# A change to a kernel

A Trainium2 kernel in Tile. Each change is traced through the code before it is run; then its result is given, and at the end why.

## The inputs

From the reference program:

~~~python
D_MODEL = 2048
BATCH = 1
SEQ = 256
DEPTH = 1
N_META = 16
LEAD = 128
N_PAD = LEAD - N_META
MIX_WIDTH = D_MODEL
ATTN_HEADS = 8
ATTN_QK_DIM = 64
ATTN_V_DIM = 2 * ATTN_QK_DIM
ATTN_WIDTH = ATTN_HEADS * ATTN_V_DIM
DN_HEADS = 8
DN_DK = 128
DN_DV = 128
DN_WIDTH = DN_HEADS * DN_DV
CONV_K = 4
CHUNK = 64
Q_BLOCK = 128
FFN_HIDDEN = -(-8 * D_MODEL // (3 * 256)) * 256
EPS = 1e-6
NEG = -1e30
A_Q = ATTN_HEADS * 2 * ATTN_QK_DIM
A_K = ATTN_HEADS * 2 * ATTN_QK_DIM
A_V = ATTN_WIDTH
D_Q = DN_HEADS * DN_DK
D_K = DN_HEADS * DN_DK
D_V = DN_WIDTH
D_Z = DN_WIDTH
D_B = DN_HEADS
D_A = DN_HEADS
COL_SIZES = (A_Q, A_K, A_V, D_Q, D_K, D_V, D_Z, D_B, D_A)
SPLITS = tuple(int(s) for s in np.cumsum(COL_SIZES)[:-1])
IN_COLS = int(sum(COL_SIZES))
CONV_CH = D_Q + D_K + D_V
kernel_name = "hymba_diffattn_gdn_alibi_meta"
_drawn_inputs = setup_inputs
def setup_inputs(seed: int = 0) -> dict:
    key = jax.random.key(seed)
    ks = jax.random.split(key, 20)
    f32 = jnp.float32
    def normal(k, shape, scale):
        return jax.random.normal(k, shape, f32) * scale
    def gain(k, shape):
        return 1.0 + 0.02 * jax.random.normal(k, shape, f32)
    dt = jnp.exp(jax.random.uniform(ks[13], (DEPTH, DN_HEADS), f32,
                                    math.log(1e-3), math.log(1e-1)))
    return {
        "x": normal(ks[0], (BATCH, SEQ, D_MODEL), 1.0),
        "meta_tokens": normal(ks[1], (N_META, D_MODEL), 1.0),
        "attn_norm_w": gain(ks[2], (DEPTH, D_MODEL)),
        "w_in": normal(ks[3], (DEPTH, D_MODEL, IN_COLS), D_MODEL ** -0.5),
        "q_norm_w": gain(ks[4], (DEPTH, ATTN_QK_DIM)),
        "k_norm_w": gain(ks[5], (DEPTH, ATTN_QK_DIM)),
        "lambda_q1": normal(ks[6], (DEPTH, ATTN_QK_DIM), 0.1),
        "lambda_k1": normal(ks[7], (DEPTH, ATTN_QK_DIM), 0.1),
        "lambda_q2": normal(ks[8], (DEPTH, ATTN_QK_DIM), 0.1),
        "lambda_k2": normal(ks[9], (DEPTH, ATTN_QK_DIM), 0.1),
        "subln_w": gain(ks[10], (DEPTH, ATTN_V_DIM)),
        "conv_w": normal(ks[11], (DEPTH, CONV_CH, CONV_K), CONV_K ** -0.5),
        "a_log": jnp.log(jax.random.uniform(ks[12], (DEPTH, DN_HEADS), f32, 1.0, 16.0)),
        "dt_bias": dt + jnp.log(-jnp.expm1(-dt)),
        "o_norm_w": gain(ks[14], (DEPTH, DN_DV)),
        "w_out": normal(ks[15], (DEPTH, MIX_WIDTH, D_MODEL), MIX_WIDTH ** -0.5),
        "ffn_norm_w": gain(ks[16], (DEPTH, D_MODEL)),
        "w_gate": normal(ks[17], (DEPTH, D_MODEL, FFN_HIDDEN), D_MODEL ** -0.5),
        "w_up": normal(ks[18], (DEPTH, D_MODEL, FFN_HIDDEN), D_MODEL ** -0.5),
        "w_down": normal(ks[19], (DEPTH, FFN_HIDDEN, D_MODEL), FFN_HIDDEN ** -0.5),
    }
def setup_inputs(seed=0):
    import zlib
    import numpy as np
    out = dict(_drawn_inputs(seed))
    spreads = {}
    factors = {'q_norm_w': 6.302,
     'k_norm_w': 5.383,
     'lambda_q1': 4.22,
     'lambda_k2': 8.0,
     'subln_w': 4.808,
     'o_norm_w': 7.491,
     'ffn_norm_w': 4.589}
    for name, (base, spread) in spreads.items():
        noise = np.random.default_rng([zlib.crc32(name.encode()), seed]).standard_normal(out[name].shape)
        drawn = base * np.exp(spread * noise) if base else spread * noise
        out[name] = __import__('jax').numpy.asarray(drawn.astype(out[name].dtype))
    for name, factor in factors.items():
        out[name] = (out[name] * factor).astype(out[name].dtype)
    return out
~~~

## The kernel

This version passes the check below. Parts that the changes do not touch are left out, as marked.

~~~python
import math
import numpy as np
import concourse.bass as bass
import concourse.tile as tile
from concourse import mybir
F32 = mybir.dt.float32
F32R = mybir.dt.float32r
AF = mybir.ActivationFunctionType
ALU = mybir.AluOpType
AX = mybir.AxisListType
PSUM = bass.MemoryType.PSUM
P = 128
D = 2048
KT = D // P
META = 16
SEQ = 256
T = META + SEQ
FFN = 5632
H = 8
EPS = 1e-6
LAMBDA_INIT = 0.8 - 0.6 * math.exp(-0.3 * 0)
NCH = FFN // 512
WBA = 16
PLANE = 8 * (16 * P + 16)
NK = (META + P, T)
KC = (0, 72, 144, T)
R1, R2 = 12, 10
WR, WS = 4, 4
WS2 = 2
WHOLE = 8
SEVEN = (2, 4, 6)
PER_STEP = 2
SLOT = 4
WARM = 14
ET = mybir.EngineType
PINNED = {ET.Activation, ET.SP}
C_AQ, C_AK, C_AV, C_DQ, C_DK, C_DV, C_DZ = (1024 * i for i in range(7))
CM = ["ident", "tri_i", "tri_s", "ones", "off16", "bd32",
      "blk", "tri_b", "blk64", "mod16"]
CMI = {n: i for i, n in enumerate(CM)}
def const_masks():
    r = np.arange(P)
    row, col = r[:, None], r[None, :]
    m = {
        "ident": row == col,
        "tri_i": row <= col,
        "tri_s": row > col,
        "ones": row >= 0,
        "blk": row // META == col // META,
        "tri_b": (row // META == col // META) & (row <= col),
        "blk64": row // 64 == col // 64,
        "off16": (row // 32 == col // 32) & (row % 32 < 16) & (col % 32 >= 16),
        "bd32": row // 32 == col // 32,
        "mod16": row % META == col % META,
    }
    m = {k: np.broadcast_to(v, (P, P)).astype(np.float32) for k, v in m.items()}
    return np.ascontiguousarray(np.stack([m[n] for n in CM], axis=1))
def const_dist():
    i = np.arange(P)[:, None]
    out = []
    for qb, nk in ((0, META + P), (1, T)):
        j = np.arange(nk - META)[None, :]
        d = (j - (i + P * qb)).astype(np.float32)
        d = np.where(j <= i + P * qb, d, np.float32(-1e30))
        out.append(np.concatenate([np.zeros((P, META), np.float32), d], axis=1))
    return np.ascontiguousarray(np.concatenate(out, axis=1).astype(np.float32))
PAR = {}
_o = 0
# ... lines 69 to 74 left out
NPAR = _o
class Ring:
    def __init__(self, pool, tag, bufs, words, slot=None):
        self.pool, self.tag, self.bufs, self.words = pool, tag, bufs, words
        self.live, self.n = 0, 0
        self.slot = slot or (lambda: True)
    def now(self, shape=None):
        assert self.live < self.bufs, self.tag
        self.live += 1
        self.n += 1
        t = self.pool.tile([P, self.words], F32, tag=self.tag, bufs=self.bufs, name=f"{self.tag}_{self.n}")
        if shape is None:
            return t
        n = math.prod(shape)
        t = t[:, 0:n]
        if len(shape) == 2:
            t = t.rearrange("p (a b) -> p a b", b=shape[1])
        return t
    def get(self, *shape):
        ok = lambda: self.live < self.bufs and self.slot()
        while not ok():
            yield ok
        return self.now(shape or None)
    def free(self, n=1):
        self.live -= n
class Tasks:
    def __init__(self, per_step):
        self.list, self.t, self.per_step = [], 0, per_step
    def spawn(self, gen, delay=1, urgent=False):
        item = [self.t + delay, gen]
        if urgent:
            i = sum(1 for x in self.list if len(x) == 3)
            self.list.insert(i, item + [1])
        else:
            self.list.append(item)
    def slot(self):
        return self.t % SLOT == 0
    def step(self):
        self.t += 1
        left = 3 * self.per_step if self.slot() else self.per_step
        for item in list(self.list):
            if left == 0:
                break
            w = item[0]
            if callable(w):
                if not w():
                    continue
            elif w > self.t:
                continue
            try:
                r = next(item[1])
                item[0] = r if callable(r) else self.t + r
            except StopIteration:
                self.list.remove(item)
            left -= 1
    def until(self, cond):
        n = 0
        while not cond():
            self.step()
            n += 1
            assert n < 10000, "side work cannot go on"
def layer(tc, xT, aw, x, w_in, w_ba, w_out, w_gate, w_up, w_down, cmask, dist, par, out):
    nc = tc.nc
    V, S, G, PE = nc.vector, nc.scalar, nc.gpsimd, nc.tensor
    def pool(name, bufs=1, space=None):
        cm = tc.tile_pool(name=name, bufs=bufs, **({"space": space} if space else {}))
        return cm, cm.__enter__()
    def bc_last(ap, n):
        return ap.unsqueeze(2).broadcast_to([ap.shape[0], ap.shape[1], n])
    def bc_mid(ap, n):
        return ap.unsqueeze(1).broadcast_to([ap.shape[0], n, ap.shape[1]])
    cm_const, const = pool("const")
    cm_w, wp = pool("wp")
    cm_mm, mmp = pool("mm", 4, PSUM)
    cm_aux, auxp = pool("aux", 4, PSUM)
    cm_big, bigp = pool("big", 4)
    cm_keep, keep = pool("keep")
    cm_d, dpool = pool("dram", 1, bass.MemoryType.DRAM)
    cm_work, wk = pool("work")
    mm = Ring(mmp, "mm", 4, 512)
    tasks = Tasks(PER_STEP)
# ... lines 156 to 162 left out
    def act_table(want):
        if act_set[0] != want:
            S.preload_act_table_set(want)
            act_set[0] = want
    def act(out_, in_, func, **kw):
        act_table("silu_and_others" if func == AF.Silu else "natural_log_exp_and_others")
        S.activation(out_, in_, func, **kw)
    def mark(k, n=1):
        done[k] = done.get(k, 0) + n
    def at_least(k, n):
        return lambda: done.get(k, 0) >= n
    win_v = w_in.rearrange("(kt p) c -> p kt c", p=P)
    wout_v = w_out.rearrange("(kt p) c -> p kt c", p=P)
    wg_v = w_gate.rearrange("(kt p) c -> p kt c", p=P)
    wu_v = w_up.rearrange("(kt p) c -> p kt c", p=P)
    wd_v = w_down.rearrange("(kt p) c -> p kt c", p=P)
    order = []
    CH_IN = []
    for col in (C_DK, C_DV, C_DQ, C_DZ):
        CH_IN += [col + 256 * g for g in range(4)]
    for g in range(4):
        CH_IN += [c + 256 * g for c in (C_AK, C_AQ, C_AV)]
    for i, col in enumerate(CH_IN):
        order += [(win_v[:, 4 * q:4 * q + 4, col:col + 256], 4, 256) for q in range(4)]
    KT_OUT = list(range(H, KT)) + list(range(H))
    for c0 in (0, 2):
        for half in (KT_OUT[:H], KT_OUT[H:]):
            for c in (c0, c0 + 1):
                order += [(wout_v[:, k:k + 2, 512 * c:512 * (c + 1)], 2, 512) for k in half[::2]]
    def w_tile(wv, q, c):
        return wv[:, 2 * q:2 * q + 2, 512 * c:512 * (c + 1)], 2, 512
    for wv in (wg_v, wu_v):
        order += [w_tile(wv, q, 0) for q in range(KT // 2)]
    forms = [("w", i) for i in range(len(order))]
    for c in range(1, NCH):
        for q in range(KT // 2):
            i = len(order)
            order += [w_tile(wv, q, c) for wv in (wg_v, wu_v)]
            forms += [("w", i), ("w", i + 1)] if q not in SEVEN else [("g", i), ("u", i), ("t", i), ("s", i)]
    i = len(order)
    for c in range(4):
        order += [w_tile(wd_v, q, c) for q in range(FFN // P // 2)]
    forms += [("w", j) for j in range(i, len(order))]
    raws, ready, sums_ = {}, {}, {}
    pos = [0, 0, 0, 0]
    more = []
    def load_to(n, parts=1, eng=nc.sync):
        while pos[0] < min(n, len(order)):
            src, a, b = order[pos[0]]
            raw = wp.tile([P, a, b], F32, tag="raw", bufs=WR, name=f"raw{pos[0]}")
            for i in range(0, a, a // parts):
                eng.dma_start(out=raw[:, i:i + a // parts], in_=src[:, i:i + a // parts])
            raws[pos[0]] = raw
            pos[0] += 1
    def split(raw, n, a, b, parts=1, rows=slice(0, None)):
        k = n % (WS + WS2) if more else 0
        if k < WS:
            hi, lo = (wp.tile([P, a, b], F32R, tag=t, bufs=WS, name=f"{t}{n}") for t in ("hi", "lo"))
        else:
            hi, lo = (more[0].tile([P, a, b], F32R, tag=f"{t}2", bufs=WS2, name=f"{t}{n}") for t in ("hi", "lo"))
        for j in range(0, a, a // parts):
            js = slice(j, j + a // parts) if parts > 1 else rows
            S.copy(hi[:, js], raw[:, js])
            V.tensor_tensor(lo[:, js], raw[:, js], hi[:, js], ALU.subtract)
        return hi, lo
    def split_to(n, parts=1):
        while pos[1] < min(n, len(forms)):
            m = pos[1]
            kind, i = forms[m]
            load_to(i + (1 if kind in "wg" else 2))
            src, a, b = order[i]
            if kind in "wg":
                ready[m] = split(raws[i], m, a, b, parts)
                if kind == "w":
                    raws.pop(i)
                    pos[3] += 1
            elif kind == "u":
                g, u = raws[i], raws[i + 1]
                sums_["t"] = more[0].tile([P, 2, 512], F32, tag="sum", bufs=2, name=f"t{i}")
                V.tensor_tensor(sums_["t"][:, 0], u[:, 0], g[:, 0], ALU.subtract)
                V.tensor_tensor(sums_["t"][:, 1], u[:, 1], u[:, 0], ALU.subtract)
                ready[m] = split(u, m, a, b, rows=slice(1, 2))
            elif kind == "t":
                g, u, t = raws.pop(i), raws.pop(i + 1), sums_["t"]
                sums_["s"] = s = more[0].tile([P, 2, 512], F32, tag="sum", bufs=2, name=f"s{i}")
# ... lines 248 to 250 left out
                ready[m] = split(t, m, a, b)
            else:
                ready[m] = split(sums_["s"], m, a, b)
            pos[1] += 1
    def next_w():
        i = pos[2]
        pos[2] += 1
        split_to(i + WS + (WS2 if more else 0))
        load_to(pos[3] + WR - 1)
        return ready.pop(i)
    XCUT = (0, 1, 2, 4, 6, 8, 10, 12, 14, 16)
    xr = [bigp.tile([P, 8, T], F32, tag="big", name=f"xr{i}") for i in range(2)]
    aw_sb = const.tile([P, KT], F32, name="aw_sb")
    nc.sync.dma_start(out=xr[0][:, 0:1, :], in_=xT[:, 0:1, :])
    nc.sync.dma_start(out=aw_sb, in_=aw)
    load_to(1, 2, S)
    act_table("natural_log_exp_and_others")
    zero = wk.tile([P, 512], mybir.dt.bfloat16, name="zero")
    V.memset(zero, 0.0)
    ps = aux.now()
    for _ in range(WARM):
        PE.matmul(ps, zero[:, 0:P], zero, start=True, stop=True)
    aux.free()
    for i, (k0, k1) in enumerate(zip(XCUT, XCUT[1:])):
        if i:
            nc.sync.dma_start(out=xr[k0 // 8][:, k0 % 8:k0 % 8 + k1 - k0, :], in_=xT[:, k0:k1, :])
        if i in (3, 5, 7):
            load_to((i + 1) // 2)
    wba_raw = wk.tile([P, KT, WBA], F32, name="wba_raw")
    ident = const.tile([P, P], F32, name="ident")
    cmsk = wk.tile([P, len(CM) - 1, P], F32, name="cmsk")
    par_sb = const.tile([P, NPAR], F32, name="par_sb")
    dist_sb = wk.tile([P, META + P + T], F32, name="dist_sb")
    def pr(n):
        a, b = PAR[n]
        return par_sb[:, a:b]
    def mk(n):
        return cmsk[:, CMI[n] - 1, :]
    eps_t = const.tile([P, 1], F32, name="eps_t")
    V.memset(eps_t, EPS)
    def rsqrt_fine(dst, src, scale, a):
        t = small(src.shape[1])
        V.tensor_scalar(a, src, scale, EPS, ALU.mult, ALU.add)
        act(dst, a, AF.Ln)
        act(dst, dst, AF.Exp, scale=-0.5)
        V.tensor_tensor(t, a, dst, ALU.mult)
        V.tensor_tensor(t, t, dst, ALU.mult)
        V.tensor_scalar(t, t, -0.5, 1.5, ALU.mult, ALU.add)
        V.tensor_tensor(dst, dst, t, ALU.mult)
    def small(n):
        smalls[0] += 1
        return const.tile([P, 17], F32, tag="small", bufs=6, name=f"small{smalls[0]}")[:, 0:n]
    smalls = [0]
    def rsqrt(dst, src, scale, power=-0.5):
        act(dst, src, AF.Ln, bias=eps_t[0:src.shape[0]], scale=scale)
        act(dst, dst, AF.Exp, scale=power)
    sqs = []
    def square(i):
        sq = r2.now([2, T])
        S.activation(sq, xr[i // 4][:, 2 * (i % 4):2 * (i % 4) + 2, :], AF.Square)
        sqs.append(sq)
        if i:
            V.tensor_tensor(sqs[0], sqs[0], sq, ALU.add)
            r2.free()
    xh = keep.tile([P, KT, T], F32R, tag="xa", bufs=2, name="xh")
    xl = keep.tile([P, KT, T], F32R, tag="xa", bufs=2, name="xl")
    for k in range(KT):
        src, w = xr[k // 8][:, k % 8, :], aw_sb[:, k:k + 1]
        S.activation(xh[:, k, :], src, AF.Copy, scale=w)
        V.scalar_tensor_tensor(xl[:, k, :], src, w, xh[:, k, :], ALU.mult, ALU.subtract)
        if k == 0:
            split_to(1, 2)
            load_to(5)
            for dst, src in ((wba_raw, w_ba), (ident, cmask[:, 0, :]), (cmsk, cmask[:, 1:]), (par_sb, par)):
                nc.sync.dma_start(out=dst, in_=src)
        elif k in (4, 8, 12):
            split_to(k // 4 + 1, 2)
# ... lines 328 to 330 left out
    rbc = wk.tile([P, T], F32, name="rbc")
# ... lines 332 to 338 left out
        ps = yield from aux.get()
# ... lines 340 to 353 left out
    ga = const.tile([P, 17], F32, name="ga")
    gb = const.tile([P, 17], F32, name="gb")
    gah = const.tile([P, 17], F32, name="gah")
    gal = const.tile([P, 17], F32, name="gal")
    eg = const.tile([P, 49], F32, name="eg")
    e_gc, e_gl, e_rem = eg[:, 0:16], eg[:, 16:32], eg[:, 32:49]
    ne_gc = const.tile([P, 16], F32, name="ne_gc")
    nlam = const.tile([P, 1], F32, name="nlam")
    wqk = const.tile([P, 1], F32, name="wqk")
    def gates():
        wba = wk.tile([P, KT, 2 * WBA], F32, name="wba")
# ... lines 365 to 386 left out
        bam = const.tile([META, WBA], F32, name="bam")
        bat = const.tile([P, 2, WBA], F32, name="bat")
# ... lines 389 to 397 left out
        sel = const.tile([P, 2, 8], F32, name="sel")
# ... lines 399 to 403 left out
        t0 = const.tile([P, 17], F32, name="t0")
        t1 = const.tile([P, 17], F32, name="t1")
# ... lines 406 to 409 left out
        lam2 = const.tile([P, 2], F32, name="lam2")
        lt = const.tile([P, 64], F32, name="lt")
# ... lines 412 to 454 left out
    DT = [None] * 5
# ... lines 456 to 463 left out
        ps = yield from aux.get(m, P)
# ... lines 465 to 474 left out
    blk64 = wk.tile([P, P], F32R, name="blk64r")
    V.tensor_copy(blk64, mk("blk64"))
    tri_s = wk.tile([P, P], F32R, name="tri_sr")
    V.tensor_copy(tri_s, mk("tri_s"))
    cwv = pr("conv_w").rearrange("p (c j) -> p c j", j=4)
    def conv_task(which, base, h, ps, t0):
        def run():
# ... lines 482 to 501 left out
            if qkv[which] is None:
                qkv[which] = keep.tile([P, H, T], F32, tag=f"{which}_c", name=f"{which}_c")
# ... lines 504 to 508 left out
    ksq = const.tile([P, 17], F32, name="ksq")
    c1 = const.tile([P, 17], F32, name="c1")
    c2 = const.tile([P, 17], F32, name="c2")
    rq = const.tile([P, 16], F32, name="rq")
    rq2 = const.tile([P, 16], F32, name="rq2")
    kP = wk.tile([P, H, META], F32, name="kP")
# ... lines 515 to 517 left out
        ps = yield from aux.get(4, P)
# ... lines 519 to 530 left out
    def k_scalars():
        yield at_least("gates", 1)
        ssk = const.tile([P, 17], F32, name="ssk")
# ... lines 534 to 540 left out
        ps = yield from aux.get(P)
        PE.transpose(ps, kPf, ident)
        yield 1
        ktm["m"] = wk.tile([P, P], F32, name="ktm_m")
# ... lines 545 to 555 left out
    def q_scalars():
        ssk = const.tile([P, 16], F32, name="ssq")
        for g in range(2):
            yield at_least(f"q{g}", 4)
            yield 3
            for n in range(2):
                yield from sums("q", g, n, ssk)
        yield at_least("z", 8)
        rsqrt_fine(rq, ssk, 1.0, small(16))
        V.tensor_scalar(rq, rq, 128.0 ** -0.5, None, ALU.mult)
        V.tensor_tensor(rq2, rq, rq, ALU.mult)
        mark("rq")
    def expand(dst, src, m, w, mask=None):
        c = P // w
        d = dst.rearrange("p h (c k) -> p h c k", k=w)
        s_ = src.unsqueeze(2).broadcast_to([P, m, c, w])
        mk_ = mask.rearrange("p (c k) -> p c k", k=w).unsqueeze(1).broadcast_to([P, m, c, w])
        V.tensor_tensor(d, s_, mk_, ALU.mult)
    big = {}
    def big_tile(n):
        if n not in big:
            big[n] = bigp.tile([P, 17, P], F32, tag="big", name=n)
        return big[n]
    def inverses(n):
# ... lines 580 to 584 left out
        d = dpool.tile([m, PLANE], F32, tag=f"d{n}", name=f"d{n}")
# ... lines 586 to 602 left out
        e = dpool.tile([q, 256], F32, tag=f"e{n}", name=f"e{n}")
# ... lines 604 to 680 left out
        ps = yield from aux.get(8, 64)
# ... lines 682 to 689 left out
    state = wk.tile([P, H, P], F32, tag="state", name="state")
    def meta_block():
# ... lines 692 to 696 left out
        ps = yield from aux.get(1, P)
# ... lines 698 to 708 left out
        c2m = const.tile([P, 8], F32, name="c2m")
        V.tensor_scalar(c2m, pr("hmask"), c2[:, 16:17], None, ALU.mult)
        yield 1
        ps = yield from aux.get(1, P)
# ... lines 713 to 725 left out
        ps = yield from aux.get(1, P)
# ... lines 727 to 742 left out
    def unit(g, n):
# ... lines 744 to 746 left out
        cs = slice(8 * n + 4 * g, 8 * n + 4 * g + 4)
# ... lines 748 to 754 left out
        ps = yield from aux.get(4, P)
# ... lines 756 to 767 left out
        ps = yield from aux.get(4, P)
# ... lines 769 to 779 left out
        ps = yield from aux.get(4, P)
# ... lines 781 to 788 left out
        ps = yield from aux.get(4, P)
# ... lines 790 to 796 left out
        ps = yield from aux.get(4, P)
# ... lines 798 to 804 left out
        ps = yield from aux.get(4, P)
# ... lines 806 to 822 left out
        ps = yield from aux.get(4, P)
# ... lines 824 to 831 left out
        so = const.tile([P, 4], F32, name=f"so{u}")
# ... lines 833 to 844 left out
        ps = yield from aux.get(4, P)
# ... lines 846 to 853 left out
        for part in ("hi", "lo"):
            if ("d", part) not in mixT:
                mixT["d", part] = bigp.tile([P, H, SEQ], F32R, tag="big", name=f"mix_d_{part}")
        hi, lo = (mixT["d", p][:, 4 * g:4 * g + 4, P * n:P * (n + 1)] for p in ("hi", "lo"))
# ... lines 858 to 862 left out
    sz = wk.tile([P, H, SEQ], F32, tag="sz", name="sz")
    def z_task(h, ps):
        yield at_least("rbc", 1)
        z = yield from r1.get(SEQ)
        V.tensor_tensor(z, ps[:, 0:SEQ], rbc[:, META:T], ALU.mult)
        mm.free()
        yield 1
        act(sz[:, h, :], z, AF.Silu)
        r1.free()
        mark("z")
# ... lines 873 to 892 left out
        hi, lo = hl[:, 0:n], hl[:, T:T + n]
# ... lines 894 to 906 left out
    def ak_task(h, ps):
        k = yield from r1.get(T)
        V.tensor_tensor(k, ps[:, 0:T], rbc, ALU.mult)
        mm.free()
        yield 1
        rk = yield from qk_norm(k, T)
        V.scalar_tensor_tensor(k, k, wqk, rk, ALU.mult, ALU.mult)
        r1.free()
        att["k", h] = k
        mark(f"att{h}")
    def aq_task(h, ps):
        q = yield from r1.get(SEQ)
        V.tensor_tensor(q, ps[:, 0:SEQ], rbc[:, META:T], ALU.mult)
        mm.free()
        yield 1
        rq_ = yield from qk_norm(q, SEQ)
        V.tensor_tensor(q, q, rq_, ALU.mult)
        r1.free()
        att["q", h] = q
        mark(f"att{h}")
        tasks.spawn(attention(h))
    def attention(h):
# ... lines 929 to 945 left out
        sm = const.tile([P, 16], F32, tag="asm", bufs=4, name=f"asm{h}")
# ... lines 947 to 1010 left out
        for part in ("hi", "lo"):
            if ("a", part) not in mixT:
                mixT["a", part] = bigp.tile([P, H, SEQ], F32R, tag="big", name=f"mix_a_{part}")
        hi, lo = mixT["a", "hi"][:, h, :], mixT["a", "lo"][:, h, :]
# ... lines 1015 to 1018 left out
    def proj(t0):
        tasks.until(lambda: mm.live <= 2)
        acc = [mm.now(), mm.now()]
        n = T - t0
        for q in range(4):
            hi, lo = next_w()
            for k in range(4):
                kt = 4 * q + k
                for c in range(2):
                    cs = slice(c * P, (c + 1) * P)
                    for i, (a, b) in enumerate(((hi, xh), (hi, xl), (lo, xh))):
                        PE.matmul(acc[c][:, 0:n], a[:, k, cs], b[:, kt, t0:T],
                                  start=(kt == 0 and i == 0), stop=(kt == KT - 1 and i == 2))
                tasks.step()
        return acc
    def after(acc, make):
        for i in range(2):
            tasks.spawn(make(i, acc[i]), urgent=True)
    tasks.spawn(input_rms(), delay=5)
    tasks.spawn(gates(), delay=10)
    tasks.spawn(k_scalars())
    tasks.spawn(meta_block())
    for n in range(2):
        for g in range(2):
            tasks.spawn(unit(g, n))
        tasks.spawn(inverses(n))
    for g in range(4):
        after(proj(0), lambda i, ps: conv_task("k", 8, 2 * g + i, ps, 0))
    for g in range(4):
        after(proj(0), lambda i, ps: conv_task("v", 16, 2 * g + i, ps, 0))
    tasks.spawn(q_scalars())
    for g in range(4):
        after(proj(META - 4), lambda i, ps: conv_task("q", 0, 2 * g + i, ps, META - 4))
    nc.sync.dma_start(out=dist_sb, in_=dist)
    for g in range(4):
        after(proj(META), lambda i, ps: z_task(2 * g + i, ps))
    for g in range(4):
        after(proj(0), lambda i, ps: ak_task(2 * g + i, ps))
        after(proj(META), lambda i, ps: aq_task(2 * g + i, ps))
        after(proj(0), lambda i, ps: av_task(2 * g + i, ps))
    def stream(kts, lhs, need=None, acc=None, last=True, ring=mm):
        first = acc is None
        if first:
            tasks.until(lambda: ring.live <= 2)
            acc = [ring.now(), ring.now()]
        for i, kt in enumerate(kts):
            if i % 2 == 0:
                hi, lo = next_w()
            if need:
                tasks.until(need(kt))
            for b in range(2):
                ah, al = lhs(kt, b)
                for j, (l, r) in enumerate(((ah, hi), (ah, lo), (al, hi))):
                    PE.matmul(acc[b], l, r[:, i % 2, :], start=(first and i == 0 and j == 0),
                              stop=(last and i == len(kts) - 1 and j == 2))
            tasks.step()
            tasks.step()
        return acc
    def lhs_mix(kt, b):
        n, k = ("a", kt) if kt < H else ("d", kt - H)
        return tuple(mixT[n, p][:, k, P * b:P * (b + 1)] for p in ("hi", "lo"))
    def need_mix(kt):
        return at_least("mix_a", kt + 1) if kt < H else at_least("mix_d", 4)
    tasks.until(at_least("chain", 4))
    x1 = [keep.tile([P, D], F32, tag=t, name=f"x1_{t}") for t in ("k_c", "q_c")]
    for b in range(2):
        nc.sync.dma_start(out=x1[b], in_=x[P * b:P * (b + 1), :])
    uh = keep.tile([P, KT, SEQ], F32R, tag="xa", bufs=2, name="uh")
    ul = keep.tile([P, KT, SEQ], F32R, tag="xa", bufs=2, name="ul")
    s2 = const.tile([P, 2, 4], F32, name="s2")
    rr = const.tile([P, 2], F32, name="rr")
    def out_task(c, b, ps):
        cs = slice(512 * c, 512 * (c + 1))
        V.tensor_tensor(x1[b][:, cs], x1[b][:, cs], ps, ALU.add)
        mm.free()
        yield 1
# ... lines 1095 to 1098 left out
        u = yield from r2.get(4, P)
        ks_ = slice(4 * c, 4 * c + 4)
        bs = slice(P * b, P * (b + 1))
        V.tensor_tensor(u, pst, bc_last(pr("ffn_w")[:, ks_], P), ALU.mult)
        aux.free()
        yield 1
        S.copy(uh[:, ks_, bs], u)
        V.tensor_tensor(ul[:, ks_, bs], u, uh[:, ks_, bs], ALU.subtract)
        mark(f"u{c}")
        yield 2
        S.activation(u.rearrange("p a b -> p (a b)"), x1[b][:, cs], AF.Square, accum_out=s2[:, b, c:c + 1])
        r2.free()
        mark("u")
    for c0 in (0, 2):
        accs = [stream(KT_OUT[:H], lhs_mix, need_mix, last=False) for _ in range(2)]
        for i in range(2):
            stream(KT_OUT[H:], lhs_mix, need_mix, acc=accs[i])
            for b in range(2):
                tasks.spawn(out_task(c0 + i, b, accs[i][b]), urgent=True)
    hT = {}
    fpool = []
    def lhs_u(kt, b):
        return uh[:, kt, P * b:P * (b + 1)], ul[:, kt, P * b:P * (b + 1)]
    def need_u(kt):
        return at_least(f"u{kt // 4}", 2)
    def ffn_rms():
        yield at_least("u", 8)
        ss = small(2)
        V.tensor_reduce(ss, s2, AX.X, ALU.add)
        rsqrt_fine(rr, ss, 1.0 / D, ss)
        mark("rr")
    rings = mm, aux
    x1d = dpool.tile([2, P, D], F32, tag="x1", name="x1d")
    def to_hT(c, b, h_):
        ring = rings[c % 2]
        pst = yield from ring.get(4, P)
        for j in range(4):
            PE.transpose(pst[:, j, :], h_[:, P * j:P * (j + 1)], ident)
        fpool[1].free()
        yield 1
        if c not in hT:
            n = f"hT{c}"
            if c < 4:
                hT[c] = bigp.tile([P, 2, 4, SEQ], F32R, tag="big", name=n)
            elif c < 7:
                hT[c] = keep.tile([P, 2, 4, SEQ], F32R, tag=("v_c", "k_c", "q_c")[c - 4], name=n)
            elif c < WHOLE:
                hT[c] = fpool[0].tile([P, 2, 4, SEQ], F32R, tag=n, name=n)
            else:
                hT[c] = fpool[0].tile([P, 4, SEQ], F32, tag=n, name=n)
        bs = slice(P * b, P * (b + 1))
        if c < WHOLE:
            S.copy(hT[c][:, 0, :, bs], pst)
            V.tensor_tensor(hT[c][:, 1, :, bs], pst, hT[c][:, 0, :, bs], ALU.subtract)
        else:
            S.copy(hT[c][:, :, bs], pst)
        ring.free()
        mark(f"hT{c}")
    def ffn_task(c, b, pg, pu):
        g_ = yield from fpool[1].get(512)
        act(g_, pg, AF.Silu, scale=rr[:, b:b + 1])
        mm.free()
        yield at_least(f"up{c}", 1)
        yield 1
        ps = pu[b]
        V.scalar_tensor_tensor(g_, ps, rr[:, b:b + 1], g_, ALU.mult, ALU.mult)
        mm.free()
        yield 2
        yield from to_hT(c, b, g_)
    sides = {}
    def side_forms(q):
        v = yield from fpool[1].get(2, SEQ)
        w = yield from fpool[1].get(4, P)
        k = slice(2 * q, 2 * q + 2)
        V.tensor_tensor(v, uh[:, k, :], ul[:, k, :], ALU.add)
        a11, a21, a12, a22 = v[:, 0, 0:P], v[:, 0, P:SEQ], v[:, 1, 0:P], v[:, 1, P:SEQ]
        V.tensor_tensor(w[:, 0], a21, a22, ALU.add)
        V.tensor_tensor(w[:, 1], w[:, 0], a11, ALU.subtract)
        V.tensor_tensor(w[:, 2], a11, a21, ALU.subtract)
        V.tensor_tensor(w[:, 3], a12, w[:, 1], ALU.subtract)
        yield 2
        sh, sl = (fpool[0].tile([P, 3, P], F32R, tag=f"{n}{q}", name=f"{n}{q}") for n in ("sh", "sl"))
        h1, l1 = uh[:, 2 * q, P:SEQ], ul[:, 2 * q, P:SEQ]
        S.copy(h1, w[:, 0])
        S.copy(sh, w[:, 1:4])
        yield 1
        V.tensor_tensor(l1, w[:, 0], h1, ALU.subtract)
        V.tensor_tensor(sl, w[:, 1:4], sh, ALU.subtract)
        fpool[1].free(2)
        sides[q] = [(h1, l1)] + [(sh[:, i], sl[:, i]) for i in range(3)]
        mark(f"side{q}")
    def mid_task(c, y, t):
        ring = rings[(c + 1) % 2]
        for _ in range(4):
            t.append((yield from fpool[1].get(512)))
        s1, w12, u3, w22 = t
        S.copy(s1, y[0])
        yield 1
        V.tensor_tensor(w12, y[1], s1, ALU.add)
        V.tensor_tensor(u3, y[2], w12, ALU.add)
        V.tensor_tensor(w22, y[3], u3, ALU.add)
        V.tensor_tensor(w12, y[3], w12, ALU.add)
        ring.free(4)
        mark(f"mid{c}")
    def end_task(c, b, x, t):
        ring = rings[c % 2]
        yield at_least(f"mid{c}", 1)
        g_, h_ = t[2 * b], t[2 * b + 1]
        r_ = rr[:, b:b + 1]
        V.tensor_tensor(g_, x[b], g_, ALU.add)
        ring.free()
        act(g_, g_, AF.Silu, scale=r_)
        yield at_least(f"up{c}", 1)
        yield 1
        V.tensor_tensor(h_, x[2 + b], h_, ALU.add)
        ring.free()
        V.scalar_tensor_tensor(h_, h_, r_, g_, ALU.mult, ALU.mult)
        fpool[1].free()
        yield 10
        yield from to_hT(c, b, h_)
    def chunk(c):
        ring, other = rings[c % 2], rings[(c + 1) % 2]
        tasks.until(lambda: ring.live == 0)
        x = [ring.now() for _ in range(4)]
        y, t = [], []
        n = KT // 2 - len(SEVEN)
        left = {("x", i): 3 * (2 * n + (len(SEVEN) if i < 3 else 0)) for i in range(4)}
        left.update({("y", i): 3 * len(SEVEN) for i in range(4)})
        todo = dict(left)
        def product(bank, a, w):
            for l, r in ((a[0], w[0]), (a[0], w[1]), (a[1], w[0])):
                first, todo[bank] = todo[bank] == left[bank], todo[bank] - 1
                PE.matmul((x if bank[0] == "x" else y)[bank[1]], l, r, start=first, stop=todo[bank] == 0)
        for q in range(KT // 2):
            k = 2 * q
            if q not in SEVEN:
                for col in range(2):
                    hi, lo = next_w()
                    for i in range(2):
                        for b in range(2):
                            product(("x", 2 * col + b), lhs_u(k + i, b), (hi[:, i], lo[:, i]))
                            tasks.step()
                    if q == KT // 2 - 1 and col == 0:
                        for b in range(2):
                            tasks.spawn(end_task(c, b, x, t), urgent=True)
                continue
            if not y:
                tasks.until(lambda: other.live == 0)
                y += [other.now() for _ in range(4)]
            tasks.until(at_least(f"side{q}", 1))
            s1, s2_, s3, s4 = sides[q]
            plan = (((("y", 0), lhs_u(k, 0), 0), (("x", 0), lhs_u(k + 1, 0), 1)), ((("x", 2), s4, 1),),
                    ((("y", 3), s1, 0), (("y", 2), s3, 1)), ((("y", 1), s2_, 0), (("x", 1), lhs_u(k + 1, 1), 1)))
            for part in plan:
                hi, lo = next_w()
                for bank, a, i in part:
                    product(bank, a, (hi[:, i], lo[:, i]))
                    tasks.step()
            if q == SEVEN[-1]:
                tasks.spawn(mid_task(c, y, t), urgent=True)
        mark(f"up{c}")
    def keep_x1():
        yield at_least("u", 8)
        for b in range(2):
            nc.sync.dma_start(out=x1d[b], in_=x1[b])
    tasks.spawn(ffn_rms())
    tasks.spawn(keep_x1())
    pg = stream(range(KT), lhs_u, need_u)
    tasks.until(lambda: not tasks.list)
    cm_work.__exit__(None, None, None)
    cm_f, fp = pool("ffn")
    fpool[:] = [fp, Ring(fp, "gact", 4, 512)]
    more.append(fp)
    pu = []
    for b in range(2):
        tasks.spawn(ffn_task(0, b, pg[b], pu), urgent=True)
    pu += stream(range(KT - 4), lhs_u, last=False)
    for q in SEVEN:
        tasks.spawn(side_forms(q))
    stream(range(KT - 4, KT), lhs_u, acc=pu)
    mark("up0")
    for c in range(1, NCH):
        chunk(c)
    def whole(c):
        yield at_least(f"hT{c}", 2)
        h = hT[c]
        if c < NCH - 1:
            if "hl" not in hT:
                hT["hl"] = keep.tile([P, NCH - 1 - WHOLE, 2, 4, SEQ], F32R, tag="xa", bufs=2, name="hT_hl")
            hi, lo = (hT["hl"][:, c - WHOLE, i] for i in range(2))
        else:
            hi, lo = (fpool[0].tile([P, 4, SEQ], F32R, tag="sum", bufs=2, name=f"hT_{n}") for n in ("hi", "lo"))
        S.copy(hi, h)
        yield 1
        V.tensor_tensor(lo, h, hi, ALU.subtract)
        hT[c] = hi, lo
        mark(f"hT{c}")
    x1n = []
    def fetch_x1():
        x1n.append(keep.tile([P, 2, D], F32, tag="xa", bufs=2, name="x1n"))
        for b in range(2):
            nc.sync.dma_start(out=x1n[0][:, b], in_=x1d[b])
        yield 1
    def lhs_h(kt, b):
        t = hT[kt // 4]
        bs = slice(P * b, P * (b + 1))
        if kt // 4 < WHOLE:
            return tuple(t[:, i, kt % 4, bs] for i in range(2))
        return tuple(t[i][:, kt % 4, bs] for i in range(2))
    def need_h(kt):
        return at_least(f"hT{kt // 4}", 2 if kt // 4 < WHOLE else 3)
    def down_task(c, b, ps, ring):
        parts = 1 if c < 3 else 2
        w = 512 // parts
        for i in range(parts):
            cs = slice(512 * c + w * i, 512 * c + w * (i + 1))
            V.tensor_tensor(x1n[0][:, b, cs], x1n[0][:, b, cs], ps[:, w * i:w * (i + 1)], ALU.add)
            nc.sync.dma_start(out=out[P * b:P * (b + 1), cs], in_=x1n[0][:, b, cs])
        ring.free()
        yield 1
    for c in range(WHOLE, NCH):
        tasks.spawn(whole(c), delay=8)
    tasks.spawn(fetch_x1(), delay=16)
    for c in range(4):
        ring = rings[(c + 1) % 2]
        acc = stream(range(FFN // P), lhs_h, need_h, ring=ring)
        for b in range(2):
            tasks.spawn(down_task(c, b, acc[b], ring), urgent=True)
    tasks.until(lambda: not tasks.list)
    cm_order.__exit__(None, None, None)
    for cm in (cm_f, cm_d, cm_keep, cm_big, cm_aux, cm_mm, cm_w, cm_const):
        cm.__exit__(None, None, None)
_ORDER = ["xT", "aw", "x", "w_in", "w_ba", "w_out", "w_gate", "w_up", "w_down", "cmask", "dist", "par"]
def lay_out(inp):
    f = {k: np.asarray(v) for k, v in inp.items()}
    x, meta = f["x"][0], f["meta_tokens"]
    xn = np.concatenate([meta, x], axis=0)
# ... lines 1336 to 1339 left out
    cols = {
        "ffn_w": f["ffn_norm_w"][0].reshape(KT, P).T,
        "conv_w": f["conv_w"][0].reshape(24, P, 4).transpose(1, 0, 2).reshape(P, 96),
        "qn": np.tile(f["q_norm_w"][0], 2)[:, None],
        "kn": np.tile(f["k_norm_w"][0], 2)[:, None],
# ... lines 1345 to 1351 left out
    for n, k in (("dtb", "dt_bias"), ("alog", "a_log")):
        v = f[k][0]
        cols[n] = np.concatenate([np.broadcast_to(np.tile(v, 2), (P, 16)), np.repeat(v, META)[:, None]], axis=1)
# ... lines 1355 to 1357 left out
    a = {
        "xT": xn.T.reshape(KT, P, T).transpose(1, 0, 2),
        "aw": f["attn_norm_w"][0].reshape(KT, P).T,
        "x": x,
        "w_in": w_in,
        "w_ba": wba.reshape(KT, P, WBA).transpose(1, 0, 2),
        "w_out": f["w_out"][0],
        "w_gate": f["w_gate"][0],
# ... lines 1366 to 1370 left out
    }
    return {k: np.ascontiguousarray(a[k]) for k in _ORDER}
def kernel(**inputs):
    import concourse.bacc as bacc
# ... lines 1375 to 1377 left out
    for name, a in lay_out(inputs).items():
        arrays[f"in_{name}_dram"] = a
        args.append(nc.dram_tensor(f"in_{name}_dram", a.shape, mybir.dt.from_np(a.dtype), kind="ExternalInput").ap())
    args.append(nc.dram_tensor("out_0_dram", (SEQ, D), F32, kind="ExternalOutput").ap())
    with tile.TileContext(nc) as tc:
        layer(tc, *args)
    r = run_bass_kernel_spmd(nc, [arrays], core_ids=[0])
    return r.results[0]["out_0_dram"].reshape(1, SEQ, D)
~~~

## The check

Each version is built for the chip and then run in the instruction-level simulator with its race detector on. The run must end, and the outputs must be finite and agree with the reference within bounds. A version can fail by a data race, a semaphore race, a deadlock, NaN or inf, wrong values, a read of memory that it has not written, or a refusal by the build. The simulator fills memory that was never written with NaN and refuses most reads of bytes that still belong to an earlier tile. Tile gives a tile its slot at its first write; tiles of one tag take their slots in the order in which the code first writes them, while other ready work may be reordered; a deadlock over slots is found when the kernel is built.

## Change 1, to the kernel above

~~~diff
--- before.py
+++ after.py
@@ -28,7 +28,8 @@
 WR, WS = 4, 4
 WS2 = 2
 WHOLE = 8
-SEVEN = (2, 4, 6)
+SEVEN = (2, 5)
+DSEVEN = (5, 7, 9, 11, 13, 15)
 PER_STEP = 2
 SLOT = 4
 WARM = 14
@@ -199,10 +200,11 @@
             i = len(order)
             order += [w_tile(wv, q, c) for wv in (wg_v, wu_v)]
             forms += [("w", i), ("w", i + 1)] if q not in SEVEN else [("g", i), ("u", i), ("t", i), ("s", i)]
-    i = len(order)
-    for c in range(4):
-        order += [w_tile(wd_v, q, c) for q in range(FFN // P // 2)]
-    forms += [("w", j) for j in range(i, len(order))]
+    for c in (0, 2):
+        for q in range(FFN // P // 2):
+            i = len(order)
+            order += [w_tile(wd_v, q, c + j) for j in range(2)]
+            forms += [("w", i), ("w", i + 1)] if q not in DSEVEN else [("g", i), ("u", i), ("t", i), ("s", i)]
     raws, ready, sums_ = {}, {}, {}
     pos = [0, 0, 0, 0]
     more = []
@@ -1166,27 +1168,27 @@
         yield 2
         yield from to_hT(c, b, g_)
     sides = {}
-    def side_forms(q):
+    def side_forms(key, h, l, sh, sl):
         v = yield from fpool[1].get(2, SEQ)
         w = yield from fpool[1].get(4, P)
-        k = slice(2 * q, 2 * q + 2)
-        V.tensor_tensor(v, uh[:, k, :], ul[:, k, :], ALU.add)
+        V.tensor_tensor(v, h, l, ALU.add)
         a11, a21, a12, a22 = v[:, 0, 0:P], v[:, 0, P:SEQ], v[:, 1, 0:P], v[:, 1, P:SEQ]
         V.tensor_tensor(w[:, 0], a21, a22, ALU.add)
         V.tensor_tensor(w[:, 1], w[:, 0], a11, ALU.subtract)
         V.tensor_tensor(w[:, 2], a11, a21, ALU.subtract)
         V.tensor_tensor(w[:, 3], a12, w[:, 1], ALU.subtract)
         yield 2
-        sh, sl = (fpool[0].tile([P, 3, P], F32R, tag=f"{n}{q}", name=f"{n}{q}") for n in ("sh", "sl"))
-        h1, l1 = uh[:, 2 * q, P:SEQ], ul[:, 2 * q, P:SEQ]
+        h1, l1 = h[:, 0, P:SEQ], l[:, 0, P:SEQ]
         S.copy(h1, w[:, 0])
         S.copy(sh, w[:, 1:4])
         yield 1
         V.tensor_tensor(l1, w[:, 0], h1, ALU.subtract)
         V.tensor_tensor(sl, w[:, 1:4], sh, ALU.subtract)
         fpool[1].free(2)
-        sides[q] = [(h1, l1)] + [(sh[:, i], sl[:, i]) for i in range(3)]
-        mark(f"side{q}")
+        sides[key] = [(h1, l1)] + [(sh[:, i], sl[:, i]) for i in range(3)]
+        mark(f"side{key}")
+    def side_tiles(i):
+        return [fpool[0].tile([P, 3, P], F32R, tag=f"{n}{i}", name=f"{n}{i}") for n in ("sh", "sl")]
     def mid_task(c, y, t):
         ring = rings[(c + 1) % 2]
         for _ in range(4):
@@ -1216,46 +1218,54 @@
         fpool[1].free()
         yield 10
         yield from to_hT(c, b, h_)
-    def chunk(c):
+    def block(c, name, nq, seven, lhs, need, mid, end):
         ring, other = rings[c % 2], rings[(c + 1) % 2]
         tasks.until(lambda: ring.live == 0)
         x = [ring.now() for _ in range(4)]
-        y, t = [], []
-        n = KT // 2 - len(SEVEN)
-        left = {("x", i): 3 * (2 * n + (len(SEVEN) if i < 3 else 0)) for i in range(4)}
-        left.update({("y", i): 3 * len(SEVEN) for i in range(4)})
+        y = []
+        n = nq - len(seven)
+        left = {("x", i): 3 * (2 * n + (len(seven) if i < 3 else 0)) for i in range(4)}
+        left.update({("y", i): 3 * len(seven) for i in range(4)})
         todo = dict(left)
         def product(bank, a, w):
             for l, r in ((a[0], w[0]), (a[0], w[1]), (a[1], w[0])):
                 first, todo[bank] = todo[bank] == left[bank], todo[bank] - 1
                 PE.matmul((x if bank[0] == "x" else y)[bank[1]], l, r, start=first, stop=todo[bank] == 0)
-        for q in range(KT // 2):
+        for q in range(nq):
             k = 2 * q
-            if q not in SEVEN:
+            if need:
+                tasks.until(need(k))
+            if q not in seven:
                 for col in range(2):
                     hi, lo = next_w()
                     for i in range(2):
                         for b in range(2):
-                            product(("x", 2 * col + b), lhs_u(k + i, b), (hi[:, i], lo[:, i]))
+                            product(("x", 2 * col + b), lhs(k + i, b), (hi[:, i], lo[:, i]))
                             tasks.step()
-                    if q == KT // 2 - 1 and col == 0:
-                        for b in range(2):
-                            tasks.spawn(end_task(c, b, x, t), urgent=True)
+                    if q == nq - 1:
+                        end(col, x)
                 continue
             if not y:
                 tasks.until(lambda: other.live == 0)
                 y += [other.now() for _ in range(4)]
-            tasks.until(at_least(f"side{q}", 1))
-            s1, s2_, s3, s4 = sides[q]
-            plan = (((("y", 0), lhs_u(k, 0), 0), (("x", 0), lhs_u(k + 1, 0), 1)), ((("x", 2), s4, 1),),
-                    ((("y", 3), s1, 0), (("y", 2), s3, 1)), ((("y", 1), s2_, 0), (("x", 1), lhs_u(k + 1, 1), 1)))
+            tasks.until(at_least(f"side{(name, q)}", 1))
+            s1, s2_, s3, s4 = sides[name, q]
+            plan = (((("y", 0), lhs(k, 0), 0), (("x", 0), lhs(k + 1, 0), 1)), ((("x", 2), s4, 1),),
+                    ((("y", 3), s1, 0), (("y", 2), s3, 1)), ((("y", 1), s2_, 0), (("x", 1), lhs(k + 1, 1), 1)))
             for part in plan:
                 hi, lo = next_w()
                 for bank, a, i in part:
                     product(bank, a, (hi[:, i], lo[:, i]))
                     tasks.step()
-            if q == SEVEN[-1]:
-                tasks.spawn(mid_task(c, y, t), urgent=True)
+            if q == seven[-1]:
+                mid(y)
+    def chunk(c):
+        t = []
+        def end(col, x):
+            if col == 0:
+                for b in range(2):
+                    tasks.spawn(end_task(c, b, x, t), urgent=True)
+        block(c, "u", KT // 2, SEVEN, lhs_u, None, lambda y: tasks.spawn(mid_task(c, y, t), urgent=True), end)
         mark(f"up{c}")
     def keep_x1():
         yield at_least("u", 8)
@@ -1273,8 +1283,9 @@
     for b in range(2):
         tasks.spawn(ffn_task(0, b, pg[b], pu), urgent=True)
     pu += stream(range(KT - 4), lhs_u, last=False)
-    for q in SEVEN:
-        tasks.spawn(side_forms(q))
+    for i, q in enumerate(SEVEN):
+        k = slice(2 * q, 2 * q + 2)
+        tasks.spawn(side_forms(("u", q), uh[:, k, :], ul[:, k, :], *side_tiles(i)))
     stream(range(KT - 4, KT), lhs_u, acc=pu)
     mark("up0")
     for c in range(1, NCH):
@@ -1287,18 +1298,25 @@
                 hT["hl"] = keep.tile([P, NCH - 1 - WHOLE, 2, 4, SEQ], F32R, tag="xa", bufs=2, name="hT_hl")
             hi, lo = (hT["hl"][:, c - WHOLE, i] for i in range(2))
         else:
-            hi, lo = (fpool[0].tile([P, 4, SEQ], F32R, tag="sum", bufs=2, name=f"hT_{n}") for n in ("hi", "lo"))
+            hi, lo = (rest[:, 4 * SEQ * i:4 * SEQ * (i + 1)].rearrange("p (a b) -> p a b", b=SEQ)
+                      for i in range(2))
         S.copy(hi, h)
         yield 1
         V.tensor_tensor(lo, h, hi, ALU.subtract)
         hT[c] = hi, lo
         mark(f"hT{c}")
-    x1n = []
-    def fetch_x1():
-        x1n.append(keep.tile([P, 2, D], F32, tag="xa", bufs=2, name="x1n"))
-        for b in range(2):
-            nc.sync.dma_start(out=x1n[0][:, b], in_=x1d[b])
-        yield 1
+    x1n = {}
+    rest = keep.tile([P, 8 * SEQ + 18 * P], F32R, tag="xa", bufs=2, name="rest")
+    def fetch_x1(p):
+        for j in range(2):
+            n = f"hT{WHOLE + j}"
+            if p == 0:
+                yield at_least(n, 3)
+            x1n[p, j] = t = fpool[0].tile([P, 2, 512], F32, tag=n, name=f"x1_{p}{j}")
+            for b in range(2):
+                cs = slice(1024 * p + 512 * j, 1024 * p + 512 * (j + 1))
+                nc.sync.dma_start(out=t[:, b], in_=x1d[b][:, cs])
+        mark("x1n")
     def lhs_h(kt, b):
         t = hT[kt // 4]
         bs = slice(P * b, P * (b + 1))
@@ -1307,23 +1325,60 @@
         return tuple(t[i][:, kt % 4, bs] for i in range(2))
     def need_h(kt):
         return at_least(f"hT{kt // 4}", 2 if kt // 4 < WHOLE else 3)
-    def down_task(c, b, ps, ring):
-        parts = 1 if c < 3 else 2
+    def down_mid(p, y):
+        yield at_least("x1n", p + 1)
+        ring = rings[(NCH + p + 1) % 2]
+        s1 = yield from fpool[1].get(512)
+        u2 = yield from fpool[1].get(512)
+        u3 = yield from fpool[1].get(512)
+        S.copy(s1, y[0])
+        yield 1
+        V.tensor_tensor(u2, y[1], s1, ALU.add)
+        V.tensor_tensor(u3, y[2], u2, ALU.add)
+        for b, c, t in ((0, 1, y[3]), (1, 1, y[3]), (0, 1, u2), (1, 1, u3), (0, 0, s1), (1, 0, u3)):
+            r_ = x1n[p, c][:, b]
+            V.tensor_tensor(r_, r_, t, ALU.add)
+        ring.free(4)
+        fpool[1].free(3)
+        mark("mid_d")
+    def down_end(p, b, c, ps):
+        yield at_least("mid_d", p + 1)
+        parts = 1 if (p, c) != (1, 1) else 2
         w = 512 // parts
         for i in range(parts):
-            cs = slice(512 * c + w * i, 512 * c + w * (i + 1))
-            V.tensor_tensor(x1n[0][:, b, cs], x1n[0][:, b, cs], ps[:, w * i:w * (i + 1)], ALU.add)
-            nc.sync.dma_start(out=out[P * b:P * (b + 1), cs], in_=x1n[0][:, b, cs])
-        ring.free()
-        yield 1
+            cs = slice(w * i, w * (i + 1))
+            r_ = x1n[p, c][:, b, cs]
+            V.tensor_tensor(r_, r_, ps[:, cs], ALU.add)
+            o = 1024 * p + 512 * c + w * i
+            nc.sync.dma_start(out=out[P * b:P * (b + 1), o:o + w], in_=r_)
+        rings[(NCH + p) % 2].free()
+    def down_side(i, q):
+        if i < len(SEVEN):
+            sh, sl = side_tiles(i)
+        else:
+            if i == len(SEVEN):
+                yield at_least(f"hT{NCH - 1}", 3)
+                t = fpool[0].tile([P, 6 * P], F32R, tag=f"hT{NCH - 1}", name=f"side{q}")
+            else:
+                o = 8 * SEQ + 6 * P * (i - len(SEVEN) - 1)
+                t = rest[:, o:o + 6 * P]
+            sh, sl = (t[:, 3 * P * j:3 * P * (j + 1)].rearrange("p (a b) -> p a b", b=P) for j in range(2))
+        k = slice(2 * q % 4, 2 * q % 4 + 2)
+        h = hT[q // 2]
+        yield from side_forms(("h", q), h[:, 0, k, :], h[:, 1, k, :], sh, sl)
     for c in range(WHOLE, NCH):
         tasks.spawn(whole(c), delay=8)
-    tasks.spawn(fetch_x1(), delay=16)
-    for c in range(4):
-        ring = rings[(c + 1) % 2]
-        acc = stream(range(FFN // P), lhs_h, need_h, ring=ring)
-        for b in range(2):
-            tasks.spawn(down_task(c, b, acc[b], ring), urgent=True)
+    for i, q in enumerate(DSEVEN):
+        tasks.spawn(down_side(i, q), delay=4)
+    tasks.spawn(fetch_x1(0), delay=16)
+    for p in range(2):
+        def end(col, x):
+            for b in range(2):
+                tasks.spawn(down_end(p, b, col, x[2 * col + b]), urgent=True)
+        block(NCH + p, "h", FFN // P // 2, DSEVEN, lhs_h, need_h,
+              lambda y: tasks.spawn(down_mid(p, y), urgent=True), end)
+        if p == 0:
+            tasks.spawn(fetch_x1(1), delay=12)
     tasks.until(lambda: not tasks.list)
     cm_order.__exit__(None, None, None)
     for cm in (cm_f, cm_d, cm_keep, cm_big, cm_aux, cm_mm, cm_w, cm_const):
~~~

### Trace

1. The diff, hunk by hunk.
   - Constants: `SEVEN` becomes (2, 5), and `DSEVEN` has six entries.
   - `order`/`forms`: w_down tiles are now interleaved as column pairs (c, c+1), with g/u/t/s forms at `DSEVEN`. Tags touched are raw, hi/lo, hi2/lo2 and sum.
   - `side_forms`: takes operands and tiles as arguments. `side_tiles` uses tags sh0, sl0, sh1, sl1.
   - `block`: the generalised `chunk`, on rings mm and aux.
   - Spawns of the two "u" sides.
   - `whole`/`rest`: chunk 10's hi/lo move from tag sum to a new tile on tag xa.
   - `fetch_x1`: quarter tiles on tags hT8 and hT9.
   - `down_mid`, `down_end`, `down_side` and the final loop over p.

2. Weight order against consumption. NCH = 11, FFN//P//2 = 22. For c=0, q=0, order holds wd(q0,c0), wd(q0,c1). `block` takes one `next_w()` per col, col 0 then col 1. At q=5 it takes four forms, and `plan` has four parts. Per p there are 16·2 + 6·4 = 56 forms, and `block` takes 56. The last q=21 is "w". The layout of g (left columns) and u (right columns) is that of wg and wu, so the t and s forms mean the same. Lines 248 to 250, inside `split_to`, are left out; the diff does not touch them, and the new pattern (sevens separated by at least one plain q) is the one they served.

3. Sum and hi/lo slots. Does down now need sum while hT_hi/hT_lo sit there? `rest[:, 4 * SEQ * i:...]` replaces those tiles, so sum carries only t and s. Form i+5 takes the slot of form i-1, whose matmuls are already in the program when `split_to(i + 6)` runs. No g/u form comes before `more.append(fp)`: the first is at chunk 1, q=2, twenty entries past the wg half of c=0, and the prefetch is at most six.

4. Accumulation counts. nq=22, n=16: x0..x2 get 3·(32+6)=114 matmuls, x3 gets 96, y gets 18 each. A plain q adds 2 products to each x, and the plan adds one each to x0, x2, x1 and one to each y. The totals agree, so `start` falls on each bank's first matmul and `stop` on its last. For the FFN, n=6: 3·(12+2)=42, 36 and 6. At q=21 col 0, x0 and x1 are complete when `end(0, x)` runs; x2 and x3 are complete at col 1. Each accumulator is one 512-word tile, one bank.

5. Algebra of the down result. `mid_task` gives C11=x0+s1, C12=x2+y1+s1+y3, C21=x1+u3, C22=x3+u3+y3. `down_mid` adds y3 and u2 to (b0,c1), y3 and u3 to (b1,c1), s1 to (b0,c0) and u3 to (b1,c0). With x[2*col+b] in `down_end`, all four match. Each VectorE add has one PSUM input at most (`y[1]` with `s1`, `r_` with `y[3]`), which respects the Trainium skill's PSUM page: two PSUM inputs would read the second as zeros.

6. Side operands. q is odd in all of `DSEVEN`, so `2*q % 4` = 2: q=5 is kt 10,11, which is hT[2][.., 2:4]; q=15 is hT[7]. All have c<8 and the [P,2,4,SEQ] form. `h1` overwrites (kt=k, b=1). Does anything still need the old block? `plan` reads lhs(k,0), lhs(k+1,0), lhs(k+1,1) and s1, never lhs(k,1); p=1 reuses `sides`. For "u", q=5 is kt 10,11, and `stream(range(KT - 4))` has issued kt 0..11 before the spawn. The old a22 is read into v before the copy.

7. Names. `mark(f"side{key}")` with key ("h", 5) and `f"side{(name, q)}"` produce the same string. `sides[name, q]` is the same tuple. `end` and the lambda read p only while `block` for that p runs, and generator arguments are bound at the spawn.

8. Size and slots of `rest`. 8·256+18·128 = 4352 words = 17408 bytes, equal to xh (16·272·4). Sides i=3,4,5 lie at 2048, 2816 and 3584, ending at 4352; hi and lo fill 0..2048, so nothing overlaps. xa has two slots: hl and rest follow uh and ul, whose last readers (chunk 10) are already issued. Whichever of hl and rest is written first, both find a slot; no third xa tile follows, since the old x1n is gone. The ffn pool loses two 1536-byte tags and gains none.

9. Reuse of hT8, hT9, hT10. `fetch_x1(0)` writes tag hT8 only after `at_least("hT8", 3)`, which `whole` marks after its S.copy and subtract are issued; hT9 likewise. The side for q=9 takes hT10 (3072 of 4096 bytes) after hT10 reaches 3. The p=1 tiles need the p=0 ones finished: `fetch_x1(1)` has delay 12, while the two col-1 `down_end` tasks are urgent with delay 1, and mid_d was reachable from q=15 on. At p=1 the until for `mm.live == 0` also demands `down_mid(0)` done. Old accessors therefore precede the new DMAs, and Tile orders the slot.

10. Could the q=9 side hang? It needs hT10 at 3, which needs `to_hT(10)` to obtain an mm bank, and block 11 takes all four mm banks at q=5, holding them until after q=15. If `to_hT(10)` came late, a cycle would close. The steps: end_task(10) is spawned at q=7 col 0 of chunk 10; `up10` is marked four steps later; it resumes, frees its banks, then `yield 10`. So `ring.get` falls roughly 12 to 15 steps into block 11. Plain q=0..4 give 5·8 = 40 steps before `tasks.until(lambda: other.live == 0)`. These tasks are urgent, first in the list. Both b are transposed well before q=5, and `whole(10)` follows.

11. The gact ring, four slots. At the down start end_task(10) holds up to four, frees two g_, then two h_ in `to_hT`. Can six sides each hold v and starve for w? `get` does not yield when slots are free, so v and w are taken in one resume. Sides free in pairs. `down_mid` needs three after q=15, when every side has finished. No cycle forms.

12. The FFN timing with (2, 5). y is taken at q=2 as before, after 16 steps, enough for `yield 10` of the previous chunk. Mid now starts after q=5 instead of 6, still after y's last product. The end tasks wait on `mid{c}`. Side 5 is awaited before the y banks are released, and its two gact slots come from ffn_task(0), which frees them through mm before q=2 passes its `other.live == 0`.

13. Ring balance in down. Block 11 uses aux for x and mm for y; `down_mid` frees rings[12%2]=mm by 4, and four `down_end` free rings[11%2]=aux by 1 each. p=1 mirrors this. y at q=5 of p=1 waits for aux at 0, met by the p=0 ends.

14. x1 residual. x1d is written by `keep_x1` before `fp` opens. `x1d[b][:, cs]` covers 1024p+512j, and out columns o=1024p+512c+w·i use the same span. Each quarter is added to the mid terms and to x exactly once, since `down_end` waits for mid_d = p+1 and `down_mid` waits for x1n = p+1.

15. Numerics. Six of 22 pairs use the seven-product form, with side operands formed in fp32 and split again into hi and lo. The sums involve a few terms of like size, so the added rounding stays near fp32 level.

16. Weighing. No fault stands. The riskiest new access is the q=9 side tile on tag hT10, closed by `yield at_least(f"hT{NCH - 1}", 3)` together with the 40 steps before the mm banks are taken. Next is the in-place h1 in hT, closed by `plan` never reading lhs(k,1). The forecast is a pass, with residual risk in scheduling margins.

Verdict before the run: it passes the check (chance of passing: 86 in 100).

### Result

The version passed the check. It also gave the right result on a Trainium2 chip.

## Why change 1 passed

A near version deadlocked:

~~~text
DeadlockException: Deadlock detected!
Tile raw332_10456 (needed by I-10457, InstDMACopy from kernel.py::216) is waiting for a slot of tag 'raw' of pool 'wp' (bufs=4); all of that tag's slots are held by raw328_10279, raw329_10308, raw330_10337, raw331_10454.
Tile hT_lo_10419 (needed by I-10435, InstTensorTensor from kernel.py::1304) is waiting for a slot of tag 'sum' of pool 'ffn' (bufs=2); all of that tag's slots are held by hT_hi_10418, t328_10423.
If the tiles on a line above must be live at the same time, raise bufs= for their tag or give some of them another tag.
  line 1425, in kernel: with tile.TileContext(nc) as tc:
~~~

From that version to this one (the hunks that bear on the fault; 2 others are left out):

~~~diff
--- before.py
+++ after.py
@@ -30,5 +30,5 @@
 WHOLE = 8
 SEVEN = (2, 5)
-DSEVEN = (4, 6, 8, 10, 12)
+DSEVEN = (5, 7, 9, 11, 13, 15)
 PER_STEP = 2
 SLOT = 4
@@ -1299,5 +1299,6 @@
             hi, lo = (hT["hl"][:, c - WHOLE, i] for i in range(2))
         else:
-            hi, lo = (fpool[0].tile([P, 4, SEQ], F32R, tag="sum", bufs=2, name=f"hT_{n}") for n in ("hi", "lo"))
+            hi, lo = (rest[:, 4 * SEQ * i:4 * SEQ * (i + 1)].rearrange("p (a b) -> p a b", b=SEQ)
+                      for i in range(2))
         S.copy(hi, h)
         yield 1
@@ -1305,13 +1306,16 @@
         hT[c] = hi, lo
         mark(f"hT{c}")
-    x1n = []
-    NX = 2 * D // 2
-    xs_ = keep.tile([P, KT * T], F32, tag="xa", bufs=2, name="x1n")
+    x1n = {}
+    rest = keep.tile([P, 8 * SEQ + 18 * P], F32R, tag="xa", bufs=2, name="rest")
     def fetch_x1(p):
-        x1n[:] = [xs_[:, 0:NX].rearrange("p (b c) -> p b c", b=2)]
-        for b in range(2):
-            nc.sync.dma_start(out=x1n[0][:, b], in_=x1d[b][:, 1024 * p:1024 * (p + 1)])
+        for j in range(2):
+            n = f"hT{WHOLE + j}"
+            if p == 0:
+                yield at_least(n, 3)
+            x1n[p, j] = t = fpool[0].tile([P, 2, 512], F32, tag=n, name=f"x1_{p}{j}")
+            for b in range(2):
+                cs = slice(1024 * p + 512 * j, 1024 * p + 512 * (j + 1))
+                nc.sync.dma_start(out=t[:, b], in_=x1d[b][:, cs])
         mark("x1n")
-        yield 1
     def lhs_h(kt, b):
         t = hT[kt // 4]
~~~

The easiest place to break was chunk 10's hi and lo, made in `whole` while the weight prefetch builds `t` and `s` in the two-slot tag `sum`. The near version took both from `sum`. Its message shows the slots held by `hT_hi_10418` and `t328_10423`, with `hT_lo_10419` waiting at I-10435.

The rule comes from the settled Tile facts: a slot is given at first write, not at `tile()`. hT_lo was declared before t328, but its write is the subtract after `yield 1`. `S.copy(hi, h)` took one slot, and the prefetch wrote t328 in that gap. Down entries start at order index 320, so 328 is q=4, the first of the near `DSEVEN`.

hT_lo then needed t328 or hT_hi to end. Likely t328's later VectorE readers stand behind I-10435, and hT_hi is needed by the down products. The four raw slots, raw328 to raw331, stay held, so raw332 waits too.

Here hi and lo are slices of `rest[:, 4 * SEQ * i:4 * SEQ * (i + 1)]`, one tile in tag `xa`, so `sum` carries only t and s. Moving the first seven-product q to 5 only delays the prefetch; that move without `rest` was not run.

The trace in hindsight. The deciding step is 3, "so sum carries only t and s", though step 16 ranked the hT10 tile as riskiest.

Step 3, "twenty entries past the wg half of c=0": that half ends at form 151 and the first g form is 164, so 13 past its end; 20 counts from its start.

Step 6, "The old a22 is read into v before the copy": `h1` overwrites the operand behind a21, `h[:, 0, P:SEQ]`, and a22 is kt=k+1. The conclusion holds, since `v` is formed from all of `h` and `l` first.

Step 12, "its two gact slots come from ffn_task(0)": that task waits for up0 with two slots, side 2 takes the other two, and its `fpool[1].free(2)` can serve side 5. Nor does `other.live == 0` show a free gact slot, since `mm.free()` comes before `to_hT`.

Step 2 leaned on left-out lines of `split_to`. The pass settles that, and the step margins of 10 and 12.

To carry over. When one tag serves both a prefetch and a pair of tiles first written on either side of a `yield`, check whether the prefetch can write a tile of that tag in between, since the slot goes to the first write and not to the `tile()` call.
